# A change to a kernel

A Trainium2 kernel in raw Bass. Each change is traced through the code before it is run; then its result is given, and at the end why.

## The inputs

From the reference program:

~~~python
D_MODEL = 1024
BATCH = 1
SEQ = 512
DEPTH = 1
EPS = 1e-6
D_FF = 2816
MLA_HEADS = 8
QK_NOPE = 64
QK_ROPE = 32
V_DIM = 64
Q_LORA = 384
KV_LORA = 256
ROPE_THETA = 10000.0
DIL_PATTERNS = ((128, 1), (512, 4), (2048, 16))
DIL_GROUPS = len(DIL_PATTERNS)
DIL_HEADS_PER_GROUP = 8
DIL_HEADS = DIL_GROUPS * DIL_HEADS_PER_GROUP
DIL_HEAD_DIM = 64
MAX_DIL = max(r for _, r in DIL_PATTERNS)
NUM_BUCKETS = 32
MAX_DISTANCE = 2048
BLK = 128
MLA_WIDTH = MLA_HEADS * V_DIM
DIL_WIDTH = DIL_HEADS_PER_GROUP * DIL_HEAD_DIM
IN_SIZES = (Q_LORA, KV_LORA, QK_ROPE,
            DIL_HEADS * DIL_HEAD_DIM, DIL_HEADS * DIL_HEAD_DIM, DIL_HEADS * DIL_HEAD_DIM,
            D_MODEL, D_MODEL)
D_IN = int(sum(IN_SIZES))
IN_OFFSETS = tuple(int(v) for v in np.cumsum(IN_SIZES)[:-1])
NEG_INF = -1e30
kernel_name = "hybrid_mla_dilated_gated_macaron"
_drawn_inputs = setup_inputs
def setup_inputs(seed: int = 0) -> dict:
    key = jax.random.key(seed)
    ks = jax.random.split(key, 24)
    def w(k, shape, fan_in):
        return jax.random.normal(k, shape, jnp.float32) * (fan_in ** -0.5)
    def gain(k, shape):
        return 1.0 + 0.02 * jax.random.normal(k, shape, jnp.float32)
    x = jax.random.normal(ks[0], (BATCH, SEQ, D_MODEL), jnp.float32)
    offset = jax.random.randint(ks[1], (BATCH, 1), 0, 4096, dtype=jnp.int32)
    positions = offset + jnp.arange(SEQ, dtype=jnp.int32)[None, :]
    L = DEPTH
    return {
        "x": x,
        "positions": positions,
        "rel_bias": 0.5 * jax.random.normal(ks[2], (NUM_BUCKETS, DIL_HEADS), jnp.float32),
        "norm_final": gain(ks[3], (D_MODEL,)),
        "ffn1_norm": gain(ks[4], (L, D_MODEL)),
        "ffn1_w_gate": w(ks[5], (L, D_MODEL, D_FF), D_MODEL),
        "ffn1_w_up": w(ks[6], (L, D_MODEL, D_FF), D_MODEL),
        "ffn1_w_down": w(ks[7], (L, D_FF, D_MODEL), D_FF),
        "mix_norm": gain(ks[8], (L, D_MODEL)),
        "w_in": w(ks[9], (L, D_MODEL, D_IN), D_MODEL),
        "b_gate": 0.01 * jax.random.normal(ks[10], (L, 2 * D_MODEL), jnp.float32),
        "q_norm": gain(ks[11], (L, Q_LORA)),
        "w_uq": w(ks[12], (L, Q_LORA, MLA_HEADS * (QK_NOPE + QK_ROPE)), Q_LORA),
        "kv_norm": gain(ks[13], (L, KV_LORA)),
        "w_ukv": w(ks[14], (L, KV_LORA, MLA_HEADS * (QK_NOPE + V_DIM)), KV_LORA),
        "w_br_mla": w(ks[15], (L, MLA_WIDTH, D_MODEL), MLA_WIDTH),
        "w_br_dil": w(ks[16], (L, DIL_WIDTH, D_MODEL), DIL_WIDTH),
        "w_out": w(ks[17], (L, D_MODEL, D_MODEL), D_MODEL),
        "ffn2_norm": gain(ks[18], (L, D_MODEL)),
        "ffn2_w_gate": w(ks[19], (L, D_MODEL, D_FF), D_MODEL),
        "ffn2_w_up": w(ks[20], (L, D_MODEL, D_FF), D_MODEL),
        "ffn2_w_down": w(ks[21], (L, D_FF, D_MODEL), D_FF),
    }
def setup_inputs(seed=0):
    import zlib
    import numpy as np
    out = dict(_drawn_inputs(seed))
    spreads = {}
    factors = {'norm_final': 8.997,
     'ffn1_norm': 6.653,
     'mix_norm': 8.0,
     'b_gate': 64.0,
     'q_norm': 8.0,
     'kv_norm': 8.0,
     'ffn2_norm': 20.25}
    for name, (base, spread) in spreads.items():
        noise = np.random.default_rng([zlib.crc32(name.encode()), seed]).standard_normal(out[name].shape)
        drawn = base * np.exp(spread * noise) if base else spread * noise
        out[name] = __import__('jax').numpy.asarray(drawn.astype(out[name].dtype))
    for name, factor in factors.items():
        out[name] = (out[name] * factor).astype(out[name].dtype)
    return out
~~~

## The kernel

This version passes the check below. Parts that the changes do not touch are left out, as marked.

~~~python
import math
from contextlib import ExitStack
import concourse.bass as bass
import numpy as np
from concourse import mybir
F32 = mybir.dt.float32
F32R = mybir.dt.float32r
I32 = mybir.dt.int32
ALU = mybir.AluOpType
ACT = mybir.ActivationFunctionType
AX = mybir.AxisListType
P = 128
SEQ = 512
BLOCKS = SEQ // P
D_MODEL = 1024
KM = D_MODEL // P
# ... lines 17 to 19 left out
MLA_HEADS, QK_NOPE, QK_ROPE, V_DIM = 8, 64, 32, 64
QK_DIM = QK_NOPE + QK_ROPE
Q_LORA, KV_LORA = 384, 256
KQ, KKV = Q_LORA // P, KV_LORA // P
# ... lines 24 to 35 left out
        unit = 2.0 ** (math.floor(math.log2(value)) + 1 - bits)
        out.append(math.floor(value / unit) * unit)
        value -= out[-1]
    return out + [value]
TWO_PI = _few_bits(2 * math.pi, 9, 4)
IN_KV = Q_LORA
IN_ROPE = IN_KV + KV_LORA
IN_Q = IN_ROPE + QK_ROPE
IN_K = IN_Q + DIL_QKV
IN_V = IN_K + DIL_QKV
IN_GATES = IN_V + DIL_QKV
TILES = 8
HALF = TILES // 2
RAW, SPLIT = 4, 2
# ... lines 50 to 55 stand in the diff
CHUNKS = {}
def _lay_out_stream():
    n = c = 0
    for name, pieces, chunks in (
        ("up1", 2 * KF, 2 * KF), ("down1", 3 * KM, KM), ("latent", 6, 6), ("mla", 2 * MLA_HEADS, 3 * MLA_HEADS),
        ("dil", 12 * PAIRS, 11 * PAIRS), ("merge", KM, 2 * KM), ("out", KM, KM),
        ("up2", 2 * KF, 2 * KF), ("down2", 3 * KM, KM),
    ):
        PIECES[name], CHUNKS[name] = n, c
        n, c = n + pieces, c + chunks
    PIECES["end"], CHUNKS["end"] = n, c
_lay_out_stream()
def first_chunk(h):
    return CHUNKS["mla"] + 3 * h
# ... lines 70 to 77 left out
C_TURN, C_PHASE, C_SIGN, C_EPS = C_FREQ + 1, C_FREQ + 2, C_FREQ + 3, C_FREQ + 4
C_END = C_FREQ + 5
G_FFN1, G_MIX, G_FFN2, G_FINAL, G_Q, G_KV = 0, KM, 2 * KM, 3 * KM, 4 * KM, 4 * KM + KQ
G_BIAS = G_KV + KKV
G_END = G_BIAS + 2 * KM
# ... lines 83 to 124 left out
def decoder_layer(nc, x_t, positions, rel_bias, gains_in, tables, onehot_in, mask_in, ffn, w_latent, w_lora_up,
# ... lines 126 to 128 left out
    def sb(name, shape, dt=F32):
        return ctx.enter_context(nc.sbuf_tensor(name, shape, dt))
    def shared(name, shape, dt=F32):
        manager = nc.sbuf_tensor(name, shape, dt)
        held.append(manager)
        return manager.__enter__()
    def give_back(n):
        for _ in range(n):
            held.pop().__exit__(None, None, None)
    def sem(name):
        return ctx.enter_context(nc.semaphore(name))
    with ctx:
        const = sb("const", [P, C_END])
        gains = sb("gains", [P, G_END])
        half_bias = sb("half_bias", [P, 2 * KM])
        stats = sb("stats", [P, 2, GROUPS, 2, 2 * BLOCKS])
        weight = sb("weight", [P, GROUPS, 4 * BLOCKS])
# ... lines 146 to 155 stand in the diff
        act_lo = sb("act_lo", [P, KM, SEQ], F32R)
        raw = sb("raw", [P, RAW, TILES * P])
        w_hi = sb("w_hi", [P, SPLIT, TILES * P], F32R)
        w_lo = sb("w_lo", [P, SPLIT, TILES * P], F32R)
        rstd = sb("rstd", [P, SEQ])
        sumsq = sb("sumsq", [P, SEQ])
# ... lines 162 to 170 stand in the diff
        exchanged = work[:, 3, 0:6 * 4 * 2 * BLOCKS]
        hid_hi = shared("hid_hi", [P, KF, SEQ], F32R)
        hid_lo = shared("hid_lo", [P, KF, SEQ], F32R)
        give_back(2)
        first_squares = shared("first_squares", [P, HALF, 2 * SEQ])
        pair_sum = shared("pair_sum", [P, 2 * SEQ])
        shared("hid_head", [P, KF + KF // 2 - 2 * HALF - 2, SEQ])
        position_i = shared("position_i", [P, SEQ], I32)
        turns = shared("turns", [P, SEQ])
        t5_onehot = shared("t5_onehot", [NUM_BUCKETS, T5_END])
        t5_mask = shared("t5_mask", [GROUP_HEADS, T5_END])
        t5_row = shared("t5_row", [GROUP_HEADS, T5_END])
        t5_rel = shared("t5_rel", [NUM_BUCKETS, GROUPS * GROUP_HEADS])
# ... lines 184 to 212 left out
        bank = [ctx.enter_context(nc.psum_tensor(f"bank{i}", [P, SEQ], F32)) for i in range(8)]
        raw_loaded = [sem(f"raw_loaded{i}") for i in range(RAW)]
        hi_ready, lo_ready = sem("hi_ready"), sem("lo_ready")
        piece_done = sem("piece_done")
        inner_done, chunk_taken = sem("inner_done"), sem("chunk_taken")
        x_loaded = [sem(f"x_loaded{k}") for k in range(KM)]
        gains_loaded, scalars_loaded = sem("gains_loaded"), sem("scalars_loaded")
        zeros_ready, position_loaded = sem("zeros_ready"), sem("position_loaded")
        const_loaded, table_loaded = sem("const_loaded"), sem("table_loaded")
        act_rounded, act_split = sem("act_rounded"), sem("act_split")
        squared, sumsq_added = sem("squared"), sem("sumsq_added")
        norm_full, root_ready, rstd_ready = sem("norm_full"), sem("root_ready"), sem("rstd_ready")
        rstd_spread, mean_ready = sem("rstd_spread"), sem("mean_ready")
        half_loaded, half_hi, half_lo = sem("half_loaded"), sem("half_hi"), sem("half_lo")
        pair_added = sem("pair_added")
        silu_ready, hid_rounded, hid_split = sem("silu_ready"), sem("hid_rounded"), sem("hid_split")
        angle_ready, rows_ready = sem("angle_ready"), sem("rows_ready")
        setup_act, setup_pe = sem("setup_act"), sem("setup_pe")
        skew_stored = sem("skew_stored")
        bias_loaded = [sem(f"bias_loaded{g}") for g in range(GROUPS)]
        own = sem("own")
        gate_ready = sem("gate_ready")
        head_ready, mask_ready = sem("head_ready"), sem("mask_ready")
        mla_scores, mla_max, mla_exp, mla_scaled = sem("mla_scores"), sem("mla_max"), sem("mla_exp"), sem("mla_scaled")
        turned, turned_taken, pv_done = sem("turned"), sem("turned_taken"), sem("pv_done")
        mixed_taken = sem("mixed_taken")
        dil_scores, dil_taken = sem("dil_scores"), sem("dil_taken")
        dil_max, dil_exp, dil_scaled = sem("dil_max"), sem("dil_exp"), sem("dil_scaled")
        v_turned, v_taken = sem("v_turned"), sem("v_taken")
# ... lines 242 to 247 stand in the diff
                sp.wait_ge(lo_ready, s + d - (RAW - 1))
            sp.dma_start(raw[:, s % RAW, 0:tiles * P], source).then_inc(raw_loaded[s % RAW], 16)
        def split_hi(act, s, d, tiles):
            act.wait_ge(raw_loaded[s % RAW], 16 * (s // RAW + 1) + 16 // RAW * d)
            if s >= SPLIT:
                act.wait_ge(piece_done, s + d - (SPLIT - 1))
            nc.scalar.activation(w_hi[:, s % SPLIT, 0:tiles * P], raw[:, s % RAW, 0:tiles * P],
                                 ACT.Copy).then_inc(hi_ready, 1)
        def split_lo(dve, s, d, tiles):
            dve.wait_ge(hi_ready, s + d + 1)
            nc.vector.tensor_tensor(w_lo[:, s % SPLIT, 0:tiles * P], raw[:, s % RAW, 0:tiles * P],
                                    w_hi[:, s % SPLIT, 0:tiles * P].bitcast(F32),
                                    ALU.subtract).then_inc(lo_ready, 1)
# ... lines 261 to 276 left out
        def _(sp):
            def load_up_turn(f, turn, i):
                for q in range(4):
# ... lines 280 to 282 left out
                    load(sp, PIECES[f"up{f + 1}"] + 4 * turn + q, 4 * i, source.rearrange("a p n -> p (a n)"), TILES)
            def load_down(f):
                with sp.Fori(0, KM // 4) as i:
                    for m in range(4):
                        row = ffn[f][1][bass.ds(4 * i + m, 1)].rearrange("a p n -> p (a n)")
                        for part, (a, b) in enumerate(DOWN_PARTS):
                            load(sp, PIECES[f"down{f + 1}"] + 3 * m + part, 12 * i, row[:, a * P:b * P], b - a)
            def load_ffn(f):
                load_up_turn(f, 0, 0)
                with sp.Fori(0, KF // 2 - 1) as i:
                    load_up_turn(f, 1, i)
                load_down(f)
            def load_x(k):
                sp.dma_start(x[:, k, :], x_t[k]).then_inc(x_loaded[k], 16)
            load_x(0)
            sp.dma_start(raw[:, 0, 0:HALF * P], ffn[0][0][0][:, 0:HALF * P]).then_inc(half_loaded, 16)
            load_x(1)
            sp.dma_start(raw[:, 0, HALF * P:TILES * P], ffn[0][0][0][:, HALF * P:TILES * P]).then_inc(raw_loaded[0], 16)
            load_x(2)
            load_x(3)
            for k in range(HALF, KM):
                sp.wait_ge(x_loaded[k - HALF], 16)
                load_x(k)
                if k == HALF + 1:
                    sp.wait_ge(x_loaded[2], 16)
                    load(sp, 1, 0, ffn[0][0][1], TILES)
            sp.wait_ge(x_loaded[HALF + 1], 16)
            load_ffn(0)
            for q in range(6):
                load(sp, PIECES["latent"] + q, 0, w_latent[q], TILES)
            s = PIECES["mla"]
            load(sp, s, 0, w_lora_up[0], LORA_TILES)
            load(sp, s + 1, 0, w_mla_gates[0], TILES)
            with sp.Fori(0, PAIRS - 1) as i:
                for h in range(2):
                    up, gate = (w[bass.ds(2 * i + h + 1, 1)].rearrange("a p n -> p (a n)") for w in (w_lora_up, w_mla_gates))
                    load(sp, s + 2 + 2 * h, 4 * i, up, LORA_TILES)
                    load(sp, s + 3 + 2 * h, 4 * i, gate, TILES)
            load(sp, s + 2 * MLA_HEADS - 2, 0, w_lora_up[MLA_HEADS - 1], LORA_TILES)
            load(sp, s + 2 * MLA_HEADS - 1, 0, w_mla_gates[MLA_HEADS - 1], TILES)
            with sp.Fori(0, PAIRS) as i:
                for q in range(10):
                    load(sp, PIECES["dil"] + q, 12 * i, w_dil[bass.ds(i, 1), q].rearrange("a p n -> p (a n)"), TILES)
                last_gate = w_dil[bass.ds(i, 1), 10].rearrange("a p n -> p (a n)")
                for part in range(2):
                    load(sp, PIECES["dil"] + 10 + part, 12 * i, last_gate[:, part * HALF * P:(part + 1) * HALF * P], HALF)
            for phase, source in (("merge", w_branches), ("out", w_out)):
                with sp.Fori(0, KM // 4) as i:
# ... lines 331 to 338 stand in the diff
        def _(pool):
            pool.wait_ge(raw_loaded[2], 16)
            pool.dma_start(const[:, 0:C_FREQ], tables[:, 0:C_FREQ]).then_inc(const_loaded, 16)
            pool.dma_start(position_i[QK_NOPE:P, :], positions.to_broadcast([P - QK_NOPE, SEQ])).then_inc(position_loaded, 16)
            pool.dma_start(t5_onehot[:, :], onehot_in).then_inc(table_loaded, 16)
            pool.dma_start(t5_mask[:, :], mask_in).then_inc(table_loaded, 16)
            pool.dma_start(t5_rel[:, :], rel_bias).then_inc(table_loaded, 16)
            pool.wait_ge(rows_ready, 1)
            row = t5_row[:, :].rearrange("h (a n) -> h a n", a=1).to_broadcast([GROUP_HEADS, COPIES, T5_END])
            pool.dma_start(skew.rearrange("c h n -> h c n"), row).then_inc(skew_stored, 16)
            pool.wait_ge(skew_stored, 16)
            pool.wait_ge(piece_done, PIECES["mla"] + 2 * MLA_HEADS - 1)
            for g, width in enumerate((2 * P, P, P)):
                for first in range(0, P, COPIES):
                    source = bass.AP(skew.tensor, T5_AT[g] + P - 1 - first,
                                     [[GROUP_HEADS * T5_END - 1, COPIES], [T5_END, GROUP_HEADS], [1, width]])
# ... lines 355 to 360 stand in the diff
                pe.wait_ge(const_loaded, 16)
                pe.wait_ge(sumsq_added, k)
                nc.tensor.matmul(out, ones, source, start=True, stop=True).then_inc(norm_full, 1)
            def token_sums(source, out, start=True, stop=True):
                for b in range(BLOCKS):
                    last = nc.tensor.matmul(out[:, b:b + 1], source[:, b * P:(b + 1) * P], ones[:, 0:1],
                                            start=start and b == 0, stop=stop, skip_group_check=True)
                return last
            def spread(n, source, out):
                pe.wait_ge(rstd_ready, n + 1)
                for b in range(BLOCKS):
                    last = nc.tensor.matmul(out[:, b * P:(b + 1) * P], source[:, b:b + 1].to_broadcast([P, P]), ident,
                                            start=True, stop=True, skip_group_check=True)
                last.then_inc(rstd_spread, 1)
            def up_turn(f, turn, i, first=False):
                for q in range(4):
# ... lines 377 to 386 left out
                    for k in range(HALF):
# ... lines 388 to 392 left out
                        if first and f == 0 and q == 2 and k == 1:
                            pe.wait_ge(const_loaded, 16)
                            pe.wait_ge(sumsq_added, KM)
                            token_sums(sumsq, bank[7]).then_inc(norm_full, 1)
                        if first and f == 0 and q == 2 and k == 3:
                            spread(0, rstd_first, bank[7])
# ... lines 399 to 404 left out
                    if first and f and q == 0:
                        norm(3 * KM + KQ + KKV, sumsq[:, :], bank[7][:, :])
# ... lines 407 to 435 left out
            for _ in range(WARM_UP):
                nc.tensor.matmul(bank[7][:, :], work[:, 0, 0:P], work[:, 0, :], start=True, stop=True)
            ffn_products(0)
            for q in range(6):
                c = CHUNKS["latent"] + q
                def before(k):
                    if q == 0:
                        pe.wait_ge(act_split, KM + k + 1)
                    if q == 1 and k == 5:
                        spread(1, rstd_mix, bank[7])
                    if q == 3 and k == 2:
                        pe.wait_ge(sumsq_added, 2 * KM + KKV)
                        token_sums(sumsq_kv, bank[4]).then_inc(norm_full, 1)
                    if q == 4 and k == 2:
                        spread(2, rstd_keys, bank[4])
# ... lines 451 to 454 left out
                if q == 0:
                    pe.wait_ge(sumsq_added, 2 * KM)
                    token_sums(sumsq, bank[7]).then_inc(norm_full, 1)
            pe.wait_ge(sumsq_added, 2 * KM + KQ + KKV)
            token_sums(sumsq, bank[7]).then_inc(norm_full, 1)
# ... lines 460 to 649 left out
                    pe.wait_ge(lo_ready, s + 4 * i + 1)
                    for branch in range(2):
                        base = branch * PAIRS
                        free_chunk(pe, c + branch + 8 * i)
                        last = multiply(s, range(base, base + PAIRS), bank[branch][:, :], lambda k: act_hi[:, base + k, :],
                                        lambda k: act_lo[:, base + k, :],
                                        before=(lambda k: pe.wait_ge(mixed_split, base + k + 1)) if q == 0 else None)
                        last.then_inc(piece_done if branch else inner_done, 1)
            with pe.Fori(0, KM // 4) as i:
                for q in range(4):
                    s, c = PIECES["out"] + q, CHUNKS["out"] + q
                    free_chunk(pe, c + 4 * i)
                    pe.wait_ge(lo_ready, s + 4 * i + 1)
                    multiply(s, range(TILES), bank[c % 2][:, :], lambda k: merged_hi[:, k, :], lambda k: merged_lo[:, k, :],
# ... lines 664 to 672 stand in the diff
            act.dma_start(const[:, C_FREQ:C_END], tables[:, C_FREQ:C_END]).then_inc(scalars_loaded, 16)
            act.wait_ge(zeros_ready, 1)
            nc.scalar.activation(mla_stats[:, 0, 0:1], work[:, 0, 0:1], ACT.Sqrt)
            def round_scaled(source, gain, hi):
                act.wait_ge(gains_loaded, 16)
                nc.scalar.activation(hi, source, ACT.Copy, scale=gain).then_inc(act_rounded, 1)
            def round_chunk(k, source, gain, hi):
                if hi is not None:
                    round_scaled(source, gain, hi)
                act.wait_ge(gains_loaded, 16)
                if not isinstance(k, int) or k:
                    act.wait_ge(sumsq_added, k)
                nc.scalar.activation(square[:, :], source, ACT.Square).then_inc(squared, 1)
            def root(n, sums, features, out):
                act.wait_ge(scalars_loaded, 16)
                act.wait_ge(norm_full, n + 1)
                nc.scalar.activation(out, sums, ACT.Sqrt, bias=const[:, C_EPS:C_EPS + 1],
                                     scale=1.0 / features).then_inc(root_ready, 1)
            def up_turn(f, turn, i, first=False, last=False):
                for j in range(2):
                    s = PIECES[f"up{f + 1}"] + 4 * turn + 2 * j
                    c = CHUNKS[f"up{f + 1}"] + 4 * turn + 2 * j
                    if first and j == 0:
                        if f:
                            split_hi(act, s + 1, 0, TILES)
                            split_hi(act, s + 2, 0, TILES)
                            root(4, bank[7][:, :], D_MODEL, square[:, :])
                        else:
                            root(0, bank[7][:, 0:BLOCKS], D_MODEL, root_first)
# ... lines 702 to 705 left out
                    nc.scalar.activation(work[:, 1, :], work[:, 0, :], ACT.Silu).then_inc(silu_ready, 1)
                    act.wait_ge(chunk_taken, c + 4 * i + 2)
                    nc.scalar.activation(hid_hi[:, bass.ds(2 * i + 2 * turn + j, 1), :],
                                         work[:, 3:4, :], ACT.Copy).then_inc(hid_rounded, 1)
            def down_turn(f, turn, i, gain, final):
                for m in range(4):
                    for part in range(3):
                        s = PIECES[f"down{f + 1}"] + 12 * turn + 3 * m + part
                        if not (final and m == 3 and part == 2) and not (turn == m == part == 0):
                            following = DOWN_PARTS[(part + 1) % 3]
                            split_hi(act, s + 1, 12 * i, following[1] - following[0])
                    act.wait_ge(chunk_taken, CHUNKS[f"down{f + 1}"] + 4 * turn + m + 4 * i + 1)
                    k = 4 * turn + m
                    chunk = bass.ds(4 * i + k, 1)
                    before = (KM, 3 * KM + KQ + KKV)[f]
                    if final and m == 2:
# ... lines 722 to 727 stand in the diff
            def square_pair(j):
                nc.scalar.activation(first_squares[:, j, :].rearrange("p (a n) -> p a n", a=2), x[:, 2 * j:2 * j + 2, :],
                                     ACT.Square).then_inc(squared, 2)
            for k in range(KM):
                act.wait_ge(x_loaded[k], 16)
                round_scaled(x[:, k, :], gains[:, G_FFN1 + k:G_FFN1 + k + 1], act_hi[:, k, :])
                if k == 0:
                    act.wait_ge(half_loaded, 16)
                    nc.scalar.activation(w_hi[:, 0, 0:HALF * P], raw[:, 0, 0:HALF * P], ACT.Copy).then_inc(half_hi, 1)
                elif k == 1:
                    act.wait_ge(raw_loaded[0], 16)
                    nc.scalar.activation(w_hi[:, 0, HALF * P:TILES * P], raw[:, 0, HALF * P:TILES * P],
                                         ACT.Copy).then_inc(hi_ready, 1)
# ... lines 741 to 747 left out
            nc.scalar.mul(half_bias[:, :], gains[:, G_BIAS:G_BIAS + 2 * KM], 0.5).then_inc(setup_act, 1)
# ... lines 749 to 753 left out
            nc.scalar.activation(rope[QK_NOPE:P, :], rope[QK_NOPE:P, :], ACT.Sin,
                                 scale=const[QK_NOPE:P, C_SIGN:C_SIGN + 1]).then_inc(setup_act, 1)
            down_turn(0, 0, 0, G_MIX, False)
            down_turn(0, 1, 0, G_MIX, False)
            def mean_root(n, features, out):
                act.wait_ge(mean_ready, n - 1)
                nc.scalar.activation(out, latent_mean, ACT.Sqrt, bias=const[:, C_EPS:C_EPS + 1],
                                     scale=1.0 / features).then_inc(root_ready, 1)
            for q in range(6):
# ... lines 763 to 768 left out
                if n is not None:
# ... lines 770 to 772 left out
                    nc.scalar.activation(square[:, :], source, ACT.Square).then_inc(squared, 1)
                    round_scaled(source, gains[:, G_Q + n:G_Q + n + 1], lat_hi[:, n, :])
                if q == 0:
                    root(1, bank[7][:, 0:BLOCKS], D_MODEL, root_mix)
                    split_hi(act, s + 3, 0, TILES)
                    act.wait_ge(const_loaded, 16)
                    nc.scalar.copy(mask_ident[:, :], ident).then_inc(mask_ready, 1)
                    nc.scalar.copy(mask_causal[:, :], causal).then_inc(mask_ready, 1)
                if q == 3:
                    mean_root(2, KV_LORA, root_keys)
                if q == 5:
                    mean_root(3, Q_LORA, root_query)
            def gate_tanh(c, k):
                act.wait_ge(chunk_taken, c + 1)
                act.wait_ge(setup_act, 1)
                nc.scalar.activation(gates[:, bass.ds(k, 1), :], work[:, 0:1, :], ACT.Tanh,
                                     bias=half_bias[:, bass.ds(k, 1)], scale=0.5).then_inc(gate_ready, 1)
            def take_values(h, i):
                act.wait_ge(turned, 4 * h + 8 * i + 1)
                nc.scalar.copy(mla_v[:, h % 2, :, :].rearrange("p b n -> p (b n)"),
                               bank[5 + (4 * h) % 2][:, 0:BLOCKS * V_DIM]).then_inc(turned_taken, 1)
            def exponentials(h, i):
                for b, source in enumerate((bank[2][:, 0:P], bank[3][:, 0:2 * P], bank[2][:, P:SEQ], bank[4][:, :])):
# ... lines 796 to 798 left out
                    nc.scalar.activation(mla_p[:, row * P:(row + b + 1) * P], source, ACT.Exp,
                                         bias=mla_stats[:, 1, b:b + 1], scale=query_scale[:, b:b + 1],
                                         accum_out=mla_stats[:, 2, b:b + 1]).then_inc(mla_exp, 1)
            def take_probs(h, i):
                for part, (at, width) in enumerate(((0, 4 * P), (4 * P, 3 * P), (7 * P, 3 * P))):
                    unit = 4 * h + 1 + part
                    act.wait_ge(turned, unit + 8 * i + 1)
                    nc.scalar.copy(probs_t[:, h % 2, at:at + width], bank[5 + unit % 2][:, 0:width]).then_inc(turned_taken, 1)
# ... lines 807 to 834 left out
            def take_dil_values(g, i):
                act.wait_ge(v_turned, g + 3 * i + 1)
                nc.scalar.copy(dil_v[:, g, :, :].rearrange("p b n -> p (b n)"), bank[3][:, :]).then_inc(v_taken, 1)
            def take_dil_probs(unit, i):
# ... lines 839 to 841 left out
                nc.scalar.copy(probs_t[:, unit % 2, 0:width], bank[5 + unit % 2][:, 0:width]).then_inc(turned_taken, 1)
# ... lines 843 to 867 left out
            for k in range(2 * PAIRS):
# ... lines 869 to 871 left out
                nc.scalar.copy(act_hi[:, k, :], mixed[:, k, :]).then_inc(mixed_rounded, 1)
            with act.Fori(0, KM // 4) as i:
                for q in range(4):
                    split_hi(act, PIECES["merge"] + q + 1, 4 * i, TILES)
                    act.wait_ge(merge_ready, q + 4 * i + 1)
                    act.wait_ge(gains_loaded, 16)
                    nc.scalar.copy(merged_hi[:, bass.ds(4 * i + q, 1), :], work[:, 2:3, :]).then_inc(merged_rounded, 1)
            for k in range(KM):
                split_hi(act, PIECES["out"] + k + 1, 0, TILES)
                act.wait_ge(chunk_taken, CHUNKS["out"] + k + 1)
                round_chunk(2 * KM + KQ + KKV + k, x[:, k, :], gains[:, G_FFN2 + k:G_FFN2 + k + 1], act_hi[:, k, :])
            up_turn(1, 0, 0, first=True)
            with act.Fori(0, KF // 2 - 2) as i:
                up_turn(1, 1, i)
# ... lines 886 to 892 stand in the diff
            def one():
                count["turn"] += 1
                return 1
            def so_far():
                return count["before"] + count["turn"] + count["earlier"]
            def enter_loop(i, per):
                count.update(before=count["before"] + count["turn"], turn=0, earlier=i * per, per=per)
            def leave_loop(turns):
                assert count["turn"] == count["per"], count
                count.update(before=count["before"] + turns * count["per"], turn=0, earlier=0)
            def split_scaled(k, source, gain, hi, lo):
                dve.wait_ge(act_rounded, k + 1)
                nc.vector.scalar_tensor_tensor(out=lo, in0=source, scalar=gain, in1=hi.bitcast(F32),
                                               op0=ALU.mult, op1=ALU.subtract).then_inc(act_split, 1)
            def split_chunk(k, source, gain, hi, lo, sums, first):
# ... lines 908 to 910 left out
                if first:
                    nc.vector.tensor_copy(sums, square[:, :]).then_inc(sumsq_added, 1)
                else:
                    dve.wait_ge(sumsq_added, k)
                    nc.vector.tensor_tensor(sums, sums, square[:, :], ALU.add).then_inc(sumsq_added, 1)
            def reciprocal_root(n, root, out):
                dve.wait_ge(root_ready, n + 1)
                nc.vector.reciprocal(out, root).then_inc(rstd_ready, 1)
                dve.wait_ge(rstd_ready, n + 1)
            def rotation_angles(q):
                rows = slice(QK_NOPE, P)
                a, n = rope[rows, :], turns[rows, :]
                def less_turns(part):
                    dve.wait_ge(own, so_far())
                    nc.vector.scalar_tensor_tensor(out=a, in0=n, scalar=-part, in1=a, op0=ALU.mult,
                                                   op1=ALU.add).then_inc(own, one())
                if q == 0:
# ... lines 928 to 931 left out
                    nc.vector.tensor_scalar(a, n, const[rows, C_FREQ:C_FREQ + 1], None, ALU.mult).then_inc(own, one())
                elif q == 1:
                    dve.wait_ge(own, so_far())
                    nc.vector.tensor_scalar(n, a, 1.0 / (2 * math.pi), const[rows, C_TURN:C_TURN + 1],
                                            ALU.mult, ALU.add).then_inc(own, one())
# ... lines 937 to 954 left out
            def up_turn(f, turn, i, first=False, rotate=False, last=False):
                for j in range(2):
# ... lines 957 to 959 left out
                    if first and j == 0:
                        if f:
                            split_lo(dve, s + 1, 0, TILES)
                            split_lo(dve, s + 2, 0, TILES)
                            reciprocal_root(4, square[:, :], rstd[:, :])
                        else:
                            reciprocal_root(0, root_first, rstd_first)
                            split_lo(dve, s + 3, 0, TILES)
                            dve.wait_ge(rstd_spread, 1)
                            nc.vector.tensor_copy(rstd[:, :], bank[7][:, :]).then_inc(own, one())
# ... lines 970 to 975 left out
                    nc.vector.tensor_tensor(work[:, 0, :], bank[c % UP_BANKS][:, :], rstd[:, :], ALU.mult).then_inc(chunk_taken, 1)
# ... lines 977 to 979 left out
                    nc.vector.tensor_tensor(work[:, 2, :], work[:, 1, :], rstd[:, :], ALU.mult).then_inc(own, one())
                    dve.wait_ge(own, so_far())
                    nc.vector.tensor_tensor(work[:, 3, :], bank[(c + 1) % UP_BANKS][:, :], work[:, 2, :], ALU.mult).then_inc(chunk_taken, 1)
# ... lines 983 to 985 left out
                    nc.vector.tensor_tensor(hid_lo[:, chunk, :], work[:, 3:4, :], hid_hi[:, chunk, :].bitcast(F32),
# ... lines 987 to 991 left out
            def down_turn(f, turn, i, gain, final):
                for m in range(4):
# ... lines 994 to 1002 left out
                    nc.vector.scalar_tensor_tensor(out=x[:, chunk, :], in0=bank[c % UP_BANKS][:, :].rearrange("p (a n) -> p a n", a=1),
                                                   scalar=0.5, in1=x[:, chunk, :],
                                                   op0=ALU.mult, op1=ALU.add).then_inc(chunk_taken, 1)
# ... lines 1006 to 1008 left out
                    if gain is not None:
                        hi, lo, g = act_hi[:, chunk, :], act_lo[:, chunk, :], gains[:, bass.ds(4 * i + k + gain, 1)]
                    if not (final and m == 3):
                        split_chunk(4 * i + k + before, x[:, chunk, :], g, hi, lo, sumsq[:, :], False)
            def clear_sums():
                nc.vector.memset(sumsq[:, :], 0.0).then_inc(own, one())
                dve.wait_ge(own, so_far())
            def gate_take(p, parity, before):
# ... lines 1017 to 1019 left out
                nc.vector.tensor_tensor(work[:, 0, :], bank[parity][:, :], rstd[:, :], ALU.mult).then_inc(chunk_taken, 1)
            nc.vector.memset(work[:, 0, :], 0.0).then_inc(zeros_ready, 1)
            for k in range(KM):
                split_scaled(k, x[:, k, :], gains[:, G_FFN1 + k:G_FFN1 + k + 1], act_hi[:, k, :], act_lo[:, k, :])
# ... lines 1024 to 1041 left out
            nc.vector.tensor_tensor(sumsq[:, :], pair_sum[:, 0:SEQ], pair_sum[:, SEQ:2 * SEQ], ALU.add).then_inc(sumsq_added, KM)
# ... lines 1043 to 1059 left out
            def take_mean(n, sums):
                dve.wait_ge(norm_full, n + 1)
                nc.vector.tensor_tensor(latent_mean, sums, rstd_square, ALU.mult).then_inc(mean_ready, 1)
            def take_root(n, root, scale, out):
                dve.wait_ge(root_ready, n + 1)
                nc.vector.reciprocal(out, root).then_inc(own, one())
                dve.wait_ge(own, so_far())
                nc.vector.scalar_tensor_tensor(out=out, in0=out, scalar=scale, in1=rstd_mix, op0=ALU.mult,
                                               op1=ALU.mult).then_inc(rstd_ready, 1)
                dve.wait_ge(rstd_ready, n + 1)
            split_lo(dve, s + 1, 0, TILES)
            for q in range(5):
                if q != 1:
                    split_lo(dve, s + q + 2, 0, LORA_TILES if q == 4 else TILES)
                if q == 1:
                    reciprocal_root(1, root_mix, rstd_mix)
                    nc.vector.tensor_tensor(rstd_square, rstd_mix, rstd_mix, ALU.mult).then_inc(own, one())
                    split_lo(dve, s + 3, 0, TILES)
                    dve.wait_ge(rstd_spread, 2)
                    nc.vector.tensor_copy(rstd[:, :], bank[7][:, :]).then_inc(own, one())
                    dve.wait_ge(own, so_far())
                if q == 3:
                    take_mean(2, bank[4][:, 0:BLOCKS])
                    take_root(2, root_keys, 1.0, rstd_keys)
                if q == 4:
                    dve.wait_ge(rstd_spread, 3)
# ... lines 1086 to 1089 left out
                sums = sumsq if n < KQ else sumsq_kv
                dve.wait_ge(act_rounded, 2 * KM + q + 1)
                nc.vector.scalar_tensor_tensor(out=lat_lo[:, n, :], in0=source, scalar=gains[:, G_Q + n:G_Q + n + 1],
                                               in1=lat_hi[:, n, :].bitcast(F32), op0=ALU.mult,
                                               op1=ALU.subtract).then_inc(chunk_taken, 1)
                dve.wait_ge(squared, 2 * KM + q + 1)
                if n in (0, KQ):
                    nc.vector.tensor_copy(sums[:, :], square[:, :]).then_inc(sumsq_added, 1)
                else:
                    dve.wait_ge(sumsq_added, 2 * KM + q)
                    nc.vector.tensor_tensor(sums[:, :], sums[:, :], square[:, :], ALU.add).then_inc(sumsq_added, 1)
                if q == 2:
                    nc.vector.tensor_tensor(work[QK_NOPE:P, 2, :], rope[QK_NOPE:P, :], rstd[QK_NOPE:P, :],
                                            ALU.mult).then_inc(own, one())
# ... lines 1104 to 1106 left out
            nc.vector.tensor_tensor(mla_k[low, 0, :], source[low, :], work[low, 2, :], ALU.mult).then_inc(own, one())
            nc.vector.tensor_tensor(rotated[low, :], source[high, :], work[high, 2, :], ALU.mult).then_inc(chunk_taken, 1)
# ... lines 1109 to 1113 left out
            take_root(3, root_query, MLA_SCALE, query_scale)
# ... lines 1115 to 1117 left out
            def take_query(h, i, parity):
# ... lines 1119 to 1121 left out
                nc.vector.tensor_tensor(out[low, :], bank[parity][low, :], rope[low, :], ALU.mult)
                if h:
                    dve.wait_ge(head_ready, h + 2 * i)
                nc.vector.tensor_tensor(rotated[low, :], bank[parity][high, :], rope[high, :], ALU.mult)\
# ... lines 1126 to 1131 left out
            def take_key_value(h, parity):
                nc.vector.tensor_tensor(mla_k[0:QK_NOPE, h % 2, :], bank[parity][0:QK_NOPE, :], rstd_kv[0:QK_NOPE, :], ALU.mult)
                nc.vector.tensor_tensor(mla_vt[QK_NOPE:P, :], bank[parity][QK_NOPE:P, :], rstd_kv[QK_NOPE:P, :], ALU.mult)\
                  .then_inc(chunk_taken, 1)
            def maxima(h, i):
# ... lines 1137 to 1141 left out
                nc.vector.scalar_tensor_tensor(out=mla_stats[:, 1, :], in0=mla_stats[:, 0, :], scalar=-1.0, in1=query_scale,
                                               op0=ALU.mult, op1=ALU.mult).then_inc(mla_max, 1)
            def normalize(h, i):
# ... lines 1145 to 1147 left out
                for b in range(BLOCKS):
                    row = b * (b + 1) // 2
                    p = mla_p[:, row * P:(row + b + 1) * P]
                    nc.vector.tensor_scalar(p, p, mla_stats[:, 3, b:b + 1], None, ALU.mult).then_inc(mla_scaled, 1)
# ... lines 1152 to 1189 left out
            def dil_maxima(g, i):
                dve.wait_ge(bias_loaded[g], 16 * (P // COPIES))
                for e in range(2):
# ... lines 1193 to 1195 left out
                    def biased(out, source, bias):
                        return nc.vector.scalar_tensor_tensor(out=out, in0=source, scalar=DIL_SCALE, in1=bias,
                                                              op0=ALU.mult, op1=ALU.add)
# ... lines 1199 to 1221 left out
            def take_projection(out, s, d, parity):
                dve.wait_ge(piece_done, s + d + 1)
                nc.vector.tensor_tensor(out, bank[parity][:, :], rstd[:, :], ALU.mult).then_inc(chunk_taken, 1)
            def group_weights(i):
# ... lines 1226 to 1228 left out
                for at, n, mask in ((0, 8, div), (64, 16, mod)):
                    size = n * 8
                    view = "p (r k e) -> p r k e"
                    nc.vector.tensor_tensor(
                        moved[:, at:at + size].rearrange(view, k=BLOCKS, e=2),
                        bank[7][:, at:at + size].rearrange(view, k=BLOCKS, e=2),
                        mask.rearrange("p (a k e) -> p a k e", a=1, e=1).to_broadcast([P, n, BLOCKS, 2]), ALU.mult).then_inc(own, one())
# ... lines 1236 to 1255 left out
                nc.vector.tensor_tensor(parts.rearrange("p (g n) -> p g n", g=GROUPS), weight[:, :, :],
                                                    sums_of, ALU.mult).then_inc(own, one())
# ... lines 1258 to 1263 left out
                nc.vector.tensor_tensor(weight[:, :, :], weight[:, :, :], inverse, ALU.mult).then_inc(own, one())
                dve.wait_ge(own, so_far())
            def scale_probs(g):
                pieces = ((0, 0, 1, 0, P), (0, 1, 3, P, 2 * P)) if g == 0 else ((1, 0, 4, (3 + 4 * g) * P, P),)
                for e in range(2):
                    for order, b, blocks, first, width in pieces:
# ... lines 1270 to 1272 left out
                        nc.vector.tensor_tensor(view, view, by.to_broadcast([P, blocks, width]),
                                                ALU.mult).then_inc(dil_scaled, 1)
# ... lines 1275 to 1308 left out
            with dve.Fori(0, KM // 4) as i:
                for q in range(4):
# ... lines 1311 to 1314 left out
                    nc.vector.scalar_tensor_tensor(out=work[:, 0:1, :], in0=gates[:, bass.ds(m, 1), :], scalar=1.0,
                                                   in1=bank[0][:, :].rearrange("p (a n) -> p a n", a=1),
                                                   op0=ALU.add, op1=ALU.mult).then_inc(chunk_taken, 1)
                    dve.wait_ge(piece_done, s + 4 * i + 1)
                    nc.vector.scalar_tensor_tensor(out=work[:, 1:2, :], in0=gates[:, bass.ds(m + KM, 1), :], scalar=1.0,
                                                   in1=bank[1][:, :].rearrange("p (a n) -> p a n", a=1),
                                                   op0=ALU.add, op1=ALU.mult).then_inc(chunk_taken, 1)
                    dve.wait_ge(chunk_taken, c + 8 * i + 2)
                    nc.vector.tensor_tensor(work[:, 2, :], work[:, 0, :], work[:, 1, :], ALU.add).then_inc(merge_ready, 1)
                    dve.wait_ge(merge_ready, q + 4 * i + 1)
                    dve.wait_ge(merged_rounded, q + 4 * i + 1)
                    nc.vector.tensor_tensor(merged_lo[:, bass.ds(m, 1), :], work[:, 2:3, :],
                                            merged_hi[:, bass.ds(m, 1), :].bitcast(F32), ALU.subtract).then_inc(merged_split, 1)
            clear_sums()
            with dve.Fori(0, KM // 4) as i:
                for q in range(4):
                    s, c = PIECES["out"] + q, CHUNKS["out"] + q
                    chunk = bass.ds(4 * i + q, 1)
                    split_lo(dve, s + 1, 4 * i, TILES)
                    dve.wait_ge(piece_done, s + 4 * i + 1)
                    nc.vector.scalar_tensor_tensor(out=x[:, chunk, :], in0=bank[c % 2][:, :].rearrange("p (a n) -> p a n", a=1),
                                                   scalar=0.5, in1=x[:, chunk, :],
                                                   op0=ALU.mult, op1=ALU.add).then_inc(chunk_taken, 1)
                    dve.wait_ge(chunk_taken, c + 4 * i + 1)
                    split_chunk(4 * i + q + 2 * KM + KQ + KKV, x[:, chunk, :], gains[:, bass.ds(4 * i + q + G_FFN2, 1)],
                                act_hi[:, chunk, :], act_lo[:, chunk, :], sumsq[:, :], False)
            up_turn(1, 0, 0, first=True)
            with dve.Fori(0, KF // 2 - 2) as i:
                enter_loop(i, 2)
                up_turn(1, 1, i)
            leave_loop(KF // 2 - 2)
            up_turn(1, KF // 2 - 1, 0, last=True)
# ... lines 1347 to 1356 stand in the diff
def _swapped(w):
    half = QK_ROPE // 2
    return np.concatenate([w, w[:, half:], w[:, :half]], axis=1)
def kernel(**inputs):
    import concourse.bacc as bacc
    from concourse.bass_utils import run_bass_kernel_spmd
    given = {k: np.asarray(v) for k, v in inputs.items()}
    arrays = {}
    def put(name, a):
        arrays[name] = np.ascontiguousarray(a)
    put("x_t", given["x"][0].T.reshape(KM, P, SEQ))
    put("positions", given["positions"])
    put("rel_bias", given["rel_bias"])
    columns = [given[n].reshape(-1, P).T for n in
               ("ffn1_norm", "mix_norm", "ffn2_norm", "norm_final", "q_norm", "kv_norm", "b_gate")]
    put("gains", np.concatenate(columns, axis=1))
# ... lines 1373 to 1405 left out
    decoder_layer(nc, a["x_t"], a["positions"], a["rel_bias"], a["gains"], a["tables"], a["onehot"], a["t5_masks"],
# ... lines 1407 to 1409 left out
    return np.ascontiguousarray(result.reshape(D_MODEL, SEQ).T).reshape(1, SEQ, D_MODEL)
~~~

## The check

Each version is built for the chip and then run in the instruction-level simulator with its race detector on. The run must end, and the outputs must be finite and agree with the reference within bounds. A version can fail by a data race, a semaphore race, a deadlock, NaN or inf, wrong values, a read of memory that it has not written, or a refusal by the build. The simulator fills memory that was never written with NaN and refuses most reads of bytes that still belong to an earlier tile. The race detector takes semaphore waits and drains, with what follows from them, as order. Queue order serves between TensorE's matmuls and transposes, except in the row-tile case below; on another engine it does not order a compute instruction's write after an earlier compute instruction's read, whatever the distance. It also counts as data races, when nothing orders them, two engines on one PSUM bank and 32-partition quadrant, reads included; two matmuls from different row tiles of one tiling mode into one bank and quadrant; and two Pool instructions in which different Q7 cores both read or both write the same 16 partitions, the cores being counted from each operand's start partition. A wait on an engine's compute instruction covers its earlier compute instructions. Most reads of SBUF or PSUM bytes last written under another tensor's name are refused, padding included.

## Change 1, to the kernel above

~~~diff
--- before.py
+++ after.py
@@ -50,6 +50,7 @@
 DOWN_PARTS = ((0, 8), (8, 15), (15, 22))
 LORA_TILES = KQ + KKV
 WARM_UP = 3
+POOL_CHUNKS = 2
 UP_BANKS = 4
 UP_SAFE = 3
 PIECES = {}
@@ -146,10 +147,10 @@
         neg_top = sb("neg_top", [P, 4 * BLOCKS])
         total = sb("total", [P, 4 * BLOCKS])
         mla_stats = sb("mla_stats", [P, 4, BLOCKS])
-        token_root = sb("token_root", [P, 4 * BLOCKS])
-        token_rstd = sb("token_rstd", [P, 6 * BLOCKS])
+        token_root = sb("token_root", [P, 6 * BLOCKS])
+        token_rstd = sb("token_rstd", [P, 8 * BLOCKS])
         small = sum(-(-n // 8) * 8 for n in (C_END, G_END, 2 * KM, 2 * GROUPS * 2 * 2 * BLOCKS, GROUPS * 4 * BLOCKS,
-                                              4 * BLOCKS, 4 * BLOCKS, 4 * BLOCKS, 4 * BLOCKS, 6 * BLOCKS))
+                                              4 * BLOCKS, 4 * BLOCKS, 4 * BLOCKS, 6 * BLOCKS, 8 * BLOCKS))
         sb("pad", [P, TILES_AT - SMALL_AT - small])
         x = sb("x", [P, KM, SEQ])
         act_hi = sb("act_hi", [P, KM, SEQ], F32R)
@@ -162,9 +163,9 @@
         square = sb("square", [P, SEQ])
         work = sb("work", [P, 4, SEQ])
         rope = sb("rope", [P, SEQ])
-        rstd_first, rstd_mix, rstd_square, rstd_keys, query_scale, latent_mean = (
-            token_rstd[:, n * BLOCKS:(n + 1) * BLOCKS] for n in range(6))
-        root_first, root_mix, root_keys, root_query = (token_root[:, n * BLOCKS:(n + 1) * BLOCKS] for n in range(4))
+        rstd_first, rstd_mix, rstd_square, rstd_keys, query_scale, latent_mean, rstd_final = (
+            token_rstd[:, n * BLOCKS:(n + 1) * BLOCKS] for n in range(7))
+        root_first, root_mix, root_keys, root_query, root_final = (token_root[:, n * BLOCKS:(n + 1) * BLOCKS] for n in range(5))
         ident = const[:, C_IDENT:C_IDENT + P]
         ones = const[:, C_ONES:C_ONES + P]
         causal = const[:, C_CAUSAL:C_CAUSAL + P]
@@ -242,6 +243,7 @@
         stats_moved, weight_ready, weight_exp = sem("stats_moved"), sem("weight_ready"), sem("weight_exp")
         mixed_rounded, mixed_split = sem("mixed_rounded"), sem("mixed_split")
         merge_ready, merged_rounded, merged_split = sem("merge_ready"), sem("merged_rounded"), sem("merged_split")
+        gain_applied, rstd_copied, pool_y_ready = sem("gain_applied"), sem("rstd_copied"), sem("pool_y_ready")
         y_ready, stored = sem("y_ready"), sem("stored")
         def load(sp, s, d, source, tiles):
             if s >= RAW:
@@ -331,8 +333,11 @@
                     for q in range(4):
                         load(sp, PIECES[phase] + q, 4 * i, source[bass.ds(4 * i + q, 1)].rearrange("a p n -> p (a n)"), TILES)
             load_ffn(1)
-            for k in range(KM):
-                sp.wait_ge(y_ready, k + 1)
+            for k in (2, 3, 0, 4, 5, 6, 1, 7):
+                if k < POOL_CHUNKS:
+                    sp.wait_ge(pool_y_ready, k + 1)
+                else:
+                    sp.wait_ge(y_ready, k - POOL_CHUNKS + 1)
                 sp.dma_start(y_t[k], x[:, k, :]).then_inc(stored, 16)
             sp.wait_ge(stored, 16 * KM)
         @block.gpsimd
@@ -355,6 +360,10 @@
                     rows = slice(first, first + COPIES)
                     table = bias0[rows, :, :] if g == 0 else bias12[rows, g - 1, :, :]
                     pool.dma_start(table, source).then_inc(bias_loaded[g], 16)
+            for k in range(POOL_CHUNKS):
+                pool.wait_ge(gain_applied, k + 1)
+                pool.wait_ge(rstd_copied, 1)
+                nc.gpsimd.tensor_tensor(x[:, k, :], work[:, k, :], rstd[:, :], ALU.mult).then_inc(pool_y_ready, 1)
         @block.tensor
         def _(pe):
             def norm(k, source, out):
@@ -664,9 +673,11 @@
                              before=(lambda k: pe.wait_ge(merged_split, k + 1)) if q == 0 else None).then_inc(piece_done, 1)
             ffn_products(1)
             pe.wait_ge(sumsq_added, 4 * KM + KQ + KKV - 1)
-            nc.tensor.matmul(bank[7][:, :], ones, sumsq[:, :], start=True, stop=False)
+            token_sums(sumsq, bank[7], stop=False)
             pe.wait_ge(squared, 4 * KM + KQ + KKV)
-            nc.tensor.matmul(bank[7][:, :], ones, square[:, :], start=False, stop=True).then_inc(norm_full, 1)
+            token_sums(square, bank[7], start=False).then_inc(norm_full, 1)
+            spread(5, rstd_final, bank[6])
+            spread(5, rstd_final, bank[5])
         @block.scalar
         def _(act):
             act.dma_start(gains[:, :], gains_in).then_inc(gains_loaded, 16)
@@ -722,6 +733,9 @@
                         nc.scalar.activation(mla_stats[:, 0, 0:1], const[:, C_EPS:C_EPS + 1], ACT.Sqrt)
                     if gain is None:
                         round_chunk(4 * i + k + before, x[:, chunk, :], None, None)
+                        if k < POOL_CHUNKS:
+                            nc.scalar.activation(work[:, k, :], x[:, k, :], ACT.Copy,
+                                                 scale=gains[:, G_FINAL + k:G_FINAL + k + 1]).then_inc(gain_applied, 1)
                     else:
                         round_chunk(4 * i + k + before, x[:, chunk, :], gains[:, bass.ds(4 * i + k + gain, 1)],
                                     act_hi[:, chunk, :])
@@ -886,7 +900,9 @@
             up_turn(1, KF // 2 - 1, 0, last=True)
             down_turn(1, 0, 0, None, False)
             down_turn(1, 1, 0, None, True)
-            root(5, bank[7][:, :], D_MODEL, square[:, :])
+            root(5, bank[7][:, 0:BLOCKS], D_MODEL, root_final)
+            act.wait_ge(rstd_spread, 5)
+            nc.scalar.copy(rstd[:, :], bank[5][:, :]).then_inc(rstd_copied, 1)
         @block.vector
         def _(dve):
             count = {"before": 0, "turn": 0, "earlier": 0, "per": 0}
@@ -1347,10 +1363,11 @@
             clear_sums()
             down_turn(1, 0, 0, None, False)
             down_turn(1, 1, 0, None, True)
-            reciprocal_root(5, square[:, :], rstd[:, :])
-            for k in range(KM):
+            reciprocal_root(5, root_final, rstd_final)
+            dve.wait_ge(rstd_spread, 4)
+            for k in range(POOL_CHUNKS, KM):
                 nc.vector.scalar_tensor_tensor(out=x[:, k, :], in0=x[:, k, :], scalar=gains[:, G_FINAL + k:G_FINAL + k + 1],
-                                               in1=rstd[:, :], op0=ALU.mult, op1=ALU.mult).then_inc(y_ready, 1)
+                                               in1=bank[6][:, :], op0=ALU.mult, op1=ALU.mult).then_inc(y_ready, 1)
 def _tiles(w):
     k, n = w.shape
     return w.reshape(k // P, P, n // P, P).transpose(2, 1, 0, 3).reshape(n // P, P, k)
~~~

### Trace

1. Inventory, in diff order.
   - `POOL_CHUNKS = 2` is new.
   - `token_root` grows from 16 to 24 columns, `token_rstd` from 24 to 32, and `small` follows; `pad` shrinks.
   - `rstd_final` and `root_final` are new views.
   - Semaphores `gain_applied`, `rstd_copied`, `pool_y_ready` are new.
   - SP stores in the order 2, 3, 0, 4, 5, 6, 1, 7 with two wait semaphores.
   - Pool multiplies `work[:, k, :]` by `rstd` into `x[:, k, :]` for k = 0, 1.
   - TensorE replaces the full-width final sums by `token_sums` into `bank[7]` and two `spread(5, ...)` into banks 6 and 5.
   - ScalarE writes `work[:, k, :]` in the final down phase, takes its root into `root_final`, and copies bank 5 to `rstd`.
   - VectorE takes the reciprocal into `rstd_final` and scales chunks 2 to 7 from bank 6.

2. Layout. `rstd_final` is n = 6, columns 24 to 27 of 32. `root_final` is n = 4, columns 16 to 19 of 24. In `small` the last five entries become 16, 16, 16, 24, 32, which match `neg_top`, `total`, `mla_stats`, `token_root`, `token_rstd`. All are multiples of 8. The pad loses 16 floats, 64 bytes a partition, so `x` stays at its address. The pad's own size depends on `SMALL_AT` and `TILES_AT`, which are left out; nothing printed puts it near zero.

3. Final sums on TensorE. The call `token_sums(sumsq, bank[7], stop=False)` issues b = 0 with start true, then b = 1, 2, 3 with start false. Do columns 1 to 3 add onto old data? The Trainium skill's PSUM page says a first matmul clears the bits of its whole bank over the written quadrants; M is 128, so all four. The b = 1 to 3 matmuls find clear bits and overwrite. The second call, `token_sums(square, bank[7], start=False)`, finds bits set in columns 0 to 3 and accumulates. Each column gets both halves, then `norm_full` rises once.

4. Waits of these sums. `sumsq_added` is awaited at 4*8+3+2-1 = 36 and `squared` at 37, as before the change. The last VectorE addition is skipped for `final and m == 3`, which agrees with 36. `square` holds chunk 7's squares, and its old later writer, the root, now writes `root_final`, so one hazard less remains. The earlier reader of `bank[7]` was `root(4, ...)`; VectorE waited `root_ready` 5 for it before its additions in the down phase, and TensorE waits for those.

5. Counts for n = 5. `norm_full`: the first norm gives 1, latent q = 0 gives 2, keys 3, query 4, the second feed-forward norm 5, the final one 6. `root(5, ...)` waits for 6. `root_ready` likewise reaches 6, and `reciprocal_root(5, ...)` waits for 6. `rstd_ready` counts n = 0, 1, 2, 3, 4, 5, so `spread(5, ...)` waits for 6, which is the increment of the write to `rstd_final`.

6. Spread counts. The printed spreads n = 0, 1, 2 bring `rstd_spread` to 1, 2, 3; n = 3 and n = 4 use no spread, n = 4 coming from the full-width norm. The two new calls give 4 after bank 6 and 5 after bank 5. VectorE's wait for 4 therefore means bank 6, and ScalarE's wait for 5 means bank 5. Both increments come from TensorE matmuls, which that skill page says complete in program order, so no wait can be met by the wrong one.

7. Values in the spread. The stationary operand is column b broadcast to 128 columns and the moving operand is the identity, so out[m, n] is the source of partition n. Four starts in one bank clear bits but keep data, so blocks 0 to 3 all survive. The result is each token's inverse root on every partition.

8. Could banks 5 or 6 still be in use? The printed final phases use `c % UP_BANKS`, banks 0 to 3, and bank 7. The earlier ScalarE copies from banks 5 and 6 belong to the attention phase; VectorE's reciprocal waits on a later ScalarE root, and the spread waits on that reciprocal, so those reads are covered. In the tail VectorE reads bank 6 after count 4 while TensorE writes bank 5; ScalarE then reads bank 5. No bank is shared at one time.

9. ScalarE's new write to `work[:, 0, :]`, k = 0. The preceding readers of row 0 are the last Silu on ScalarE and VectorE's own work. Queue order does not help a write after a read here. Does anything order it? VectorE consumes the Silu through `silu_ready`, its product depends on that, and the down chunk's `chunk_taken` increment comes later on VectorE. ScalarE waits `chunk_taken` at `CHUNKS["down2"] + 1` before the write. The same path covers row 1 with its VectorE reader for `work[:, 2, :]`. At k = 1 the wait is one higher. The tests in `turn`, `m` give k = 0, 1 only at turn 0; k = 2 and k = 7 skip the copy.

10. The copy's operands: fp32 SBUF, `ACT.Copy` with a per-partition scale, the form `round_scaled` already uses; `gains_loaded` is waited in `round_chunk` before it. The read of `x[:, k, :]` follows VectorE's `chunk_taken`. Some VectorE lines of `down_turn` are left out; those printed write `x`, not `work`.

11. Write of `rstd` by ScalarE. VectorE read `rstd` in every second-phase up turn. ScalarE waits `rstd_spread` 5, TensorE waited `rstd_ready` 6, and that VectorE instruction lies behind those reads. The write is ordered, and Pool reads `rstd` only after `rstd_copied` 1.

12. Pool trips. k = 0 waits `gain_applied` 1, k = 1 waits 2; both increments are ScalarE's in order. Writing `x[:, 0, :]` overwrites bytes read by ScalarE's square and copy, covered by `gain_applied`, and updated by VectorE, covered through `rstd_copied`. Operands are three SBUF tensors, so the rule that GpSimd cannot touch PSUM is respected. Both instructions start at partition 0, so each core keeps its own 16 partitions.

13. VectorE's final loop: `x` in SBUF, a pointer gain, and bank 6 as its one PSUM tensor input, which is legal. Its write to `x[:, 7, :]` comes after `root_ready` 6, behind ScalarE's square of that chunk. Values are x * gain * inverse root, as in the Pool path.

14. SP: k = 2 waits `y_ready` 1, 3 waits 2, 0 waits `pool_y_ready` 1, 4, 5, 6 wait 3, 4, 5, 1 waits 2, 7 waits 6. Six VectorE and two Pool increments exist. `stored` ends at 128. Can the order stall? No producer waits for SP's stores, so the mixed order costs only time.

15. Weighing: no access is left unordered in the printed lines, and counts agree. The riskiest new access is ScalarE's write into `work[:, k, :]`, closed by `act.wait_ge(chunk_taken, ...)` behind VectorE's use of the Silu result. The unseen pad size is the main remainder. The forecast is that the check is passed.

Verdict before the run: it passes the check (chance of passing: 90 in 100).

### Result

The version passed the check. It also gave the right result on a Trainium2 chip.

## Why change 1 passed

A near version failed with a data race:

~~~text
PsumBankConflict: PSUM bank conflict (core 0): Activation READ(bank6) and the earlier DVE READ(bank6) both use PSUM bank 6, partitions 0-31, and nothing orders them: the earlier instruction is DVE instruction #943 and engine Activation is only synchronized with DVE instructions through #937.
[cut]
~~~

From that version to this one:

~~~diff
--- before.py
+++ after.py
@@ -902,6 +902,6 @@
             down_turn(1, 1, 0, None, True)
             root(5, bank[7][:, 0:BLOCKS], D_MODEL, root_final)
-            act.wait_ge(rstd_spread, 4)
-            nc.scalar.copy(rstd[:, :], bank[6][:, :]).then_inc(rstd_copied, 1)
+            act.wait_ge(rstd_spread, 5)
+            nc.scalar.copy(rstd[:, :], bank[5][:, :]).then_inc(rstd_copied, 1)
         @block.vector
         def _(dve):
~~~

The tail could most easily have broken at the two readers of the spread inverse root. VectorE takes `in1=bank[6][:, :]` for chunks 2 to 7, while ScalarE copies the same values to `rstd` for Pool. Each waits only for TensorE, and nothing orders one reader against the other.

The near version had ScalarE run `act.wait_ge(rstd_spread, 4)` and copy `bank[6][:, :]`. Its message reports a conflict between the Activation read of bank6 and DVE read #943, with Activation synchronized only through #937. The gap of six equals VectorE's six scaling instructions, so #937 is likely the reciprocal and #943 likely the last scaling.

This version keeps `spread(5, rstd_final, bank[6])` and `spread(5, rstd_final, bank[5])` apart. ScalarE waits for `rstd_spread` 5 and reads `bank[5][:, :]`, so the readers use different banks. That two reads of one bank and quadrant collide comes from the message and the check; the PSUM page also says reads against reads raise an error on the chip. This version ran right on the chip; the near one has no chip run shown.

The new write to `work[:, k, :]` follows `act.wait_ge(chunk_taken, ...)`, behind VectorE's use of the Silu result.

The trace in hindsight. Step 8 decided the case: VectorE reads bank 6, ScalarE reads bank 5, and "No bank is shared at one time". Step 6 gives the counts that keep the waits distinct, 4 for bank 6 and 5 for bank 5. Its words "n = 3 and n = 4 use no spread" rest partly on left-out TensorE lines. Step 2's pad size and step 10's unseen VectorE lines of `down_turn` were also open. The passing run settles that the build accepts the pad and that those lines bring no reported race in this version. Step 15 ranks the `work` write as riskiest; the near run shows the bank split mattered as much.

To carry over. When a change gives a second engine its own read of a PSUM result, check whether both readers can run at once in one bank and quadrant. A shared wait on the producer does not order the two reads.
